# A change to a kernel

A Trainium2 kernel in Tile for eight cores. Each change is traced through the code before it is run; then its result is given, and at the end why.

## The inputs

From the reference program:

~~~python
D_MODEL = 1024
BATCH = 1
SEQ = 256
DEPTH = 1
CHUNK = 64
N_META = 16
CONV_CH = D_MODEL
CONV_WIDTH = 31
FOX_HEADS = 16
FOX_HEAD_DIM = 64
FOX_WIDTH = FOX_HEADS * FOX_HEAD_DIM
Q_BLOCK = 128
N_EXPERTS = 32
TOP_K = 4
D_EXPERT = D_MODEL
SWIGLU_ALPHA = 1.702
SWIGLU_LIMIT = 7.0
MOE_BLOCK = 256
RMS_EPS = 1e-5
LN_EPS = 1e-5
FORGET_BIAS_INIT = 3.0
OFF_GLU = 0
OFF_Q = OFF_GLU + 2 * CONV_CH
OFF_K = OFF_Q + FOX_WIDTH
OFF_V = OFF_K + FOX_WIDTH
OFF_F = OFF_V + FOX_WIDTH
OFF_GA = OFF_F + FOX_HEADS
OFF_GB = OFF_GA + D_MODEL
IN_COLS = OFF_GB + D_MODEL
kernel_name = 'hybrid_conv_fox_moe_streaming_block'
_drawn_inputs = setup_float32
def setup_float32(seed: int = 0) -> dict:
    key = jax.random.key(0)
    ks = jax.random.split(key, 24)
    f32 = jnp.float32
    nrm = lambda k, shape, s: jax.random.normal(k, shape, f32) * s
    b_in = nrm(ks[4], (DEPTH, IN_COLS), 0.02).at[:, OFF_F:OFF_GA].add(FORGET_BIAS_INIT)
    return {
        'x': nrm(ks[0], (BATCH, SEQ, D_MODEL), 1.0),
        'meta_tokens': nrm(ks[1], (N_META, D_MODEL), 1.0),
        'attn_norm_g': 1.0 + nrm(ks[2], (DEPTH, D_MODEL), 0.05),
        'w_in': nrm(ks[3], (DEPTH, D_MODEL, IN_COLS), D_MODEL ** -0.5),
        'b_in': b_in,
        'conv_w': nrm(ks[5], (DEPTH, CONV_WIDTH, CONV_CH), CONV_WIDTH ** -0.5),
        'conv_b': nrm(ks[6], (DEPTH, CONV_CH), 0.02),
        'conv_ln_g': 1.0 + nrm(ks[7], (DEPTH, CONV_CH), 0.05),
        'conv_ln_b': nrm(ks[8], (DEPTH, CONV_CH), 0.02),
        'w_conv_out': nrm(ks[9], (DEPTH, CONV_CH, D_MODEL), CONV_CH ** -0.5),
        'w_attn_out': nrm(ks[10], (DEPTH, FOX_WIDTH, D_MODEL), FOX_WIDTH ** -0.5),
        'w_mix_out': nrm(ks[11], (DEPTH, D_MODEL, D_MODEL), D_MODEL ** -0.5),
        'ffn_norm_g': 1.0 + nrm(ks[12], (DEPTH, D_MODEL), 0.05),
        'router_w': nrm(ks[13], (DEPTH, D_MODEL, N_EXPERTS), D_MODEL ** -0.5),
        'router_b': nrm(ks[14], (DEPTH, N_EXPERTS), 0.01),
        'w_gu': nrm(ks[15], (DEPTH, N_EXPERTS, D_MODEL, 2 * D_EXPERT), D_MODEL ** -0.5),
        'b_gu': nrm(ks[16], (DEPTH, N_EXPERTS, 2 * D_EXPERT), 0.01),
        'w_down': nrm(ks[17], (DEPTH, N_EXPERTS, D_EXPERT, D_MODEL), D_EXPERT ** -0.5),
        'b_down': nrm(ks[18], (DEPTH, N_EXPERTS, D_MODEL), 0.01),
        'final_norm_g': 1.0 + nrm(ks[19], (D_MODEL,), 0.05),
    }
def setup_float32(seed=0):
    import zlib
    import numpy as np
    out = dict(_drawn_inputs(seed))
    spreads = {}
    factors = {'b_gu': 8.0, 'b_down': 8.0}
    for name, (base, spread) in spreads.items():
        noise = np.random.default_rng([zlib.crc32(name.encode()), seed]).standard_normal(out[name].shape)
        drawn = base * np.exp(spread * noise) if base else spread * noise
        out[name] = __import__('jax').numpy.asarray(drawn.astype(out[name].dtype))
    for name, factor in factors.items():
        out[name] = (out[name] * factor).astype(out[name].dtype)
    return out
def setup_inputs():
    return {k: jnp.asarray(v).astype(jnp.bfloat16) for k, v in setup_float32(0).items()}
~~~

## The kernel

This version passes the check below. Parts that the changes do not touch are left out, as marked.

~~~python
import contextlib
import concourse.bass as bass
from concourse import mybir
BF = mybir.dt.bfloat16
F32 = mybir.dt.float32
OP = mybir.AluOpType
AF = mybir.ActivationFunctionType
AXL = mybir.AxisListType
GROUP = [list(range(8))]
AX = ("core_a", "core_b", "hbm")
CAP = 64
NE = 4
def input_shard_spec():
    return {
        "w_gu": (None, AX, None, None),
        "w_down": (None, AX, None, None),
        "b_gu": (None, AX, None),
        "b_down": (None, AX, None),
        "conv_w": (None, None, AX),
        "conv_b": (None, AX),
        "conv_ln_g": (None, AX),
        "conv_ln_b": (None, AX),
# ... lines 23 to 26 left out
def kernel(tc, ins, outs):
# ... lines 28 to 30 left out
    with es:
        const = es.enter_context(tc.tile_pool(name="const", bufs=1))
        wp = es.enter_context(tc.tile_pool(name="wp", bufs=8))
        sp_pid = nc.sync.partition_id()
        gp = nc.gpsimd
        mid = contextlib.ExitStack()
        early = mid.enter_context(tc.tile_pool(name="early", bufs=1))
        xt = early.tile([128, 2, 1024], BF, name="xt")
        mt = early.tile([16, 1024], BF, name="mt")
        weights = [[wp.tile([128, 8, 1024], BF, name="wt") for _ in range(3)]]
# ... lines 41 to 44 left out
        rowa = early.tile([39, 128], BF, name="rowa")
        rowb = early.tile([10, 128], BF, name="rowb")
# ... lines 47 to 50 left out
        wf = early.tile([128, 8, 2], BF, name="wf")
        bf2 = early.tile([2, 1], BF, name="bf2")
        wgrp = {}
        chain = []
        DEPTH = 4
        def sload(out, in_, throttle=True):
            d = nc.sync.dma_start(out=out, in_=in_)
            if throttle and len(chain) >= DEPTH:
                tc.add_manual_dep(d.ins, chain[-DEPTH].ins.name, mybir.DependencyInfo(mybir.DependencyClass.Sync, mybir.DependencyReason.DATA), reason="dma depth")
            chain.append(d)
        def wcols(name, off, throttle=True):
            w = early.tile([128, 8, 128], BF, name="w_" + name, tag="wg", bufs=5)
            for hf in range(2):
                sload(w[:, 4 * hf:4 * hf + 4, :], win[:, 4 * hf:4 * hf + 4, bass.ds(sp_pid * 128 + off, 128)], throttle)
            wgrp[name] = w
# ... lines 66 to 68 left out
        wcols("k", 3072, False)
        nc.sync.dma_start(out=wf[:], in_=win[:, :, bass.ds(sp_pid * 2 + 5120, 2)])
        nc.sync.dma_start(out=rowb[0:5, :], in_=b_in[0, 0:5120].rearrange("(g c) -> g c", c=1024)[:, bass.ds(sp_pid * 128, 128)])
        nc.sync.dma_start(out=rowb[5:7, :], in_=b_in[0, 5136:7184].rearrange("(g c) -> g c", c=1024)[:, bass.ds(sp_pid * 128, 128)])
        nc.sync.dma_start(out=bf2[:], in_=b_in[0, bass.ds(sp_pid * 2 + 5120, 2)].rearrange("(h o) -> h o", o=1))
        wcols("q", 2048)
        wcols("v", 4096)
        wco = const.tile([128, 8, 128], BF, name="wco")
        wao = const.tile([128, 8, 128], BF, name="wao")
        for w, nm in ((wco, "w_conv_out"), (wao, "w_attn_out")):
            for hf in range(2):
                sload(w[:, 4 * hf:4 * hf + 4, :], ins[nm][0].rearrange("(k p) c -> p k c", p=128)[:, 4 * hf:4 * hf + 4, :])
        wmix = const.tile([128, 1024], BF, name="wmix")
        sload(wmix[:], ins["w_mix_out"][0])
        wcols("ga", 5136)
        wcols("gb", 6160)
        smalls = []
        xo = const.tile([128, 256], BF, name="xo")
        for c in range(4):
            smalls.append((xo[32 * c:32 * c + 32, :], ins["x"][0].rearrange("(t r) n -> t r n", t=2)[:, bass.ds(sp_pid * 16, 16), c * 256:c * 256 + 256]))
        grow = const.tile([4, 2, 256], BF, name="grow")
        rw = const.tile([128, 8, 32], BF, name="rw")
        rbb = const.tile([32, 32], BF, name="rbb")
        bgg = const.tile([8, NE, 128], BF, name="bgg")
        bgu = const.tile([8, NE, 128], BF, name="bgu")
        bdn = const.tile([NE, 1024], BF, name="bdn")
        smalls.append((rw[:].rearrange("p (c h) e -> p c (h e)", h=2), ins["router_w"][0].rearrange("(c p h) e -> p c (h e)", c=4, h=2)))
        smalls.append((rbb[:], ins["router_b"][0].unsqueeze(0).to_broadcast([32, 32])))
        smalls.append((grow[:, 0, :], ins["ffn_norm_g"][0].rearrange("(c n) -> c n", c=4)))
        smalls.append((grow[:, 1, :], ins["final_norm_g"].rearrange("(c n) -> c n", c=4)))
        smalls.append((bgg[:], ins["b_gu"][0][:, 0:1024].rearrange("e (j p) -> j e p", p=128)))
        smalls.append((bgu[:], ins["b_gu"][0][:, 1024:2048].rearrange("e (j p) -> j e p", p=128)))
        smalls.append((bdn[:], ins["b_down"][0]))
        def wload(out, in_, throttle):
            sload(out, in_, throttle)
            if smalls and len(chain) % 2:
                o, i = smalls.pop(0)
                nc.sync.dma_start(out=o, in_=i)
        def load_expert(e, tiles, load, k0=0):
            for k in range(k0, 8):
                load(tiles[0][:, k, :], ins["w_gu"][0, e, k * 128:(k + 1) * 128, 0:1024])
            if e < NE - 1:
                for k in range(8):
                    load(tiles[1][:, k, :], ins["w_gu"][0, e, k * 128:(k + 1) * 128, 1024:2048])
            else:
                wuv = ins["w_gu"][0, e, :, 1024:2048].rearrange("(k p) c -> p k c", p=128)
                for q in range(4):
                    for hf in range(2):
# ... lines 117 to 123 left out
        for e in range(NE):
            if e > 0:
                weights.append([wp.tile([128, 8, 1024], BF, name="wt") for _ in range(3)])
            load_expert(e, weights[e], lambda o, i: wload(o, i, e < 3), 2 if e == 0 else 0)
        warm = const.tile([128, 2], F32, name="warm")
        nc.vector.memset(warm[:], 0.0)
        ident = const.tile([128, 128], BF, name="ident")
        gp.memset(ident[:], 1.0)
        gp.affine_select(out=ident[:], in_=ident[:], pattern=[[-1, 128]], compare_op=OP.is_equal, fill=0.0, base=0, channel_multiplier=1)
        onesf = const.tile([128, 128], F32, name="onesf")
        nc.vector.memset(onesf[:], 1.0)
        mhalf = const.tile([128, 3], F32, name="mhalf")
        nc.vector.memset(mhalf[:], -0.5)
        identf = const.tile([128, 128], F32, name="identf")
        gp.tensor_copy(identf[:], ident[:])
        cmask = const.tile([128, 128], BF, name="cmask")
        gp.memset(cmask[:], 0.0)
        gp.affine_select(out=cmask[:], in_=cmask[:], pattern=[[-1, 128]], compare_op=OP.is_ge, fill=-1.0e30, base=0, channel_multiplier=1)
        selh = early.tile([2, 2, 128], BF, name="selh")
        for h in range(2):
            gp.tensor_copy(selh[:, h, :], ident[0:2, h:h + 1].to_broadcast([2, 128]))
        lnw = const.tile([128, 1], BF, name="lnw")
        gp.memset(lnw[:], 1.0 / 1024)
        ones4 = early.tile([2, 272], F32, name="ones4")
        gp.memset(ones4[:], 1.0)
        for i, nm in enumerate(("conv_b", "conv_ln_g", "conv_ln_b")):
            gp.dma_start(out=rowb[7 + i:8 + i, :], in_=ins[nm][:, :])
        ps = mid.enter_context(tc.tile_pool(name="ps", bufs=2, space=bass.MemoryType.PSUM))
        BA, BB, BQ, BK, BV, BGA, BGB, CB, LG, LB = range(10)
        ET = mybir.EngineType
        order = tc.manual_schedule(engines={ET.PE, ET.Activation, ET.DVE})
        order.__enter__()
        V, A, T = nc.vector, nc.scalar, nc.tensor
        sqj = early.tile([128, 1024], BF, name="sqj")
        sqk = early.tile([128, 1024], BF, name="sqk", tag="dg")
        ssq = early.tile([128, 4], F32, name="ssq")
        gp.memset(ssq[:], 1.0)
        glu = early.tile([128, 286], BF, name="glu")
# ... lines 162 to 164 left out
        def spin(p, n):
            for _ in range(n):
                T.matmul(p[:, 0:256], ob16[:, 0:128], ob16, start=True, stop=True, skip_group_check=True)
        spin(ps.tile([128, 512], F32, name="acc"), 20)
        pra = ps.tile([128, 39], BF, name="tr")
        T.transpose(pra[:], rowa[:], ident[0:39, 0:39])
        cola = const.tile([128, 8], F32, name="cola")
        V.tensor_copy(cola[:], pra[:, 0:8])
        hcw = early.tile([128, 31], F32, name="hcw")
        V.tensor_scalar(out=hcw[:], in0=pra[:, 8:39], scalar1=0.5, scalar2=None, op0=OP.mult)
        diag = early.tile([128, 31, 128], BF, name="diag")
        def pool_diags(a, b):
            for w in range(a, b):
                gp.tensor_scalar(out=diag[:, w, :], in0=ident[:], scalar1=hcw[:, w:w + 1], scalar2=None, op0=OP.mult)
        pool_diags(0, 6)
        todo = list(range(11, 31))
        def diags(n):
            for _ in range(min(n, len(todo))):
                w = todo.pop(0)
                V.tensor_scalar(out=diag[:, w, :], in0=ident[:], scalar1=hcw[:, w:w + 1], scalar2=None, op0=OP.mult)
        xnT = early.tile([128, 8, 272], BF, name="xnT")
        for k in range(8):
            pt = ps.tile([128, 272], BF, name=("tr", "sc", "mm", "acc")[k % 4])
            ksl = slice(k * 128, (k + 1) * 128)
            T.transpose(pt[:, 0:16], mt[:, ksl], ident[0:16, 0:16])
            for t in range(2):
                T.transpose(pt[:, 16 + 128 * t:144 + 128 * t], xt[:, t, ksl], ident[:])
            if k % 2 == 0:
                V.tensor_scalar(out=xnT[:, k, :], in0=pt[:], scalar1=cola[:, k:k + 1], scalar2=None, op0=OP.mult)
# ... lines 194 to 196 left out
        V.scalar_tensor_tensor(out=sqk[:], in0=xt[:, 1, :], scalar=1.0 / 1024, in1=xt[:, 1, :], op0=OP.mult, op1=OP.mult, accum_out=ssq[:, 1:2])
        A.activation(sqj[:, 0:512], xt[:, 0, 0:512], AF.Square, scale=1.0 / 32, accum_out=ssq[:, 0:1])
        V.scalar_tensor_tensor(out=sqk[:, 0:512], in0=xt[:, 0, 512:1024], scalar=1.0 / 1024, in1=xt[:, 0, 512:1024], op0=OP.mult, op1=OP.mult, accum_out=ssq[:, 3:4])
        rst = early.tile([128, 3], F32, name="rst")
        V.tensor_scalar(out=ssq[:, 1:3], in0=ssq[:, 1:3], scalar1=1e-5, scalar2=None, op0=OP.add)
        gp.tensor_tensor(out=rst[:, 1:3], in0=ssq[:, 1:3], in1=mhalf[:, 0:2], op=OP.pow)
        V.tensor_scalar(out=ssq[:, 0:1], in0=ssq[:, 0:1], scalar1=ssq[:, 3:4], scalar2=1e-5, op0=OP.add, op1=OP.add)
        gp.tensor_tensor(out=rst[:, 0:1], in0=ssq[:, 0:1], in1=mhalf[:, 0:1], op=OP.pow)
        for w in range(6, 11):
            A.mul(diag[:, w, :], ident[:], hcw[:, w:w + 1])
        rbc = early.tile([128, 272], F32, name="rbc")
        def mm8(name, lo=0):
            w = wgrp[name]
            p = ps.tile([128, 272], F32, name="mm")
            for k in range(8):
                T.matmul(p[:, 0:272 - lo], w[:, k, :], xnT[:, k, lo:272], start=(k == 0), stop=(k == 7))
            return p
        def scaled(name, p, lo=0):
            o = early.tile([128, 272], F32, name="o_" + name, tag="o", bufs=3)
            V.tensor_tensor(out=o[:, 0:272 - lo], in0=p[:, 0:272 - lo], in1=rbc[:, lo:272], op=OP.mult)
            return o
        pb = mm8("b")
        pa = mm8("a")
        dgr = early.tile([128, 272], F32, name="dgr")
        diags(2)
        V.tensor_scalar(out=dgr[:, 144:272], in0=ident[:], scalar1=rst[:, 1:2], scalar2=None, op0=OP.mult)
        V.tensor_scalar(out=dgr[0:16, 0:16], in0=ident[0:16, 0:16], scalar1=rst[0:16, 2:3], scalar2=None, op0=OP.mult)
        diags(1)
        V.tensor_scalar(out=dgr[:, 16:144], in0=ident[:], scalar1=rst[:, 0:1], scalar2=None, op0=OP.mult)
        prb = ps.tile([128, 272], F32, name="tr")
        T.matmul(prb[:, 0:16], onesf[0:16, :], dgr[0:16, 0:16], start=True, stop=True)
        T.matmul(prb[:, 16:272], onesf[:], dgr[:, 16:272], start=True, stop=True)
        prow = ps.tile([128, 10], BF, name="tr")
        T.transpose(prow[:], rowb[:], ident[0:10, 0:10])
        pf = ps.tile([128, 272], F32, name="acc")
        for k in range(8):
            T.matmul(pf[0:2, :], wf[:, k, :], xnT[:, k, :], start=(k == 0), stop=(k == 7))
        A.copy(rbc[:], prb[:])
        diags(3)
        colv = const.tile([128, 10], F32, name="colv")
        V.tensor_copy(colv[:], prow[:])
        half = const.tile([128, 10], F32, name="half")
        V.tensor_scalar(out=half[:], in0=colv[:], scalar1=0.5, scalar2=None, op0=OP.mult)
        ob = scaled("b", pb)
        sgb = early.tile([128, 272], F32, name="sgb")
        A.activation(sgb[:], ob[:], AF.Tanh, bias=half[:, BB:BB + 1], scale=0.5)
        oa = scaled("a", pa)
        V.tensor_scalar(out=oa[:], in0=oa[:], scalar1=colv[:, BA:BA + 1], scalar2=None, op0=OP.add)
        V.scalar_tensor_tensor(out=glu[:, 14:286], in0=sgb[:], scalar=1.0, in1=oa[:], op0=OP.add, op1=OP.mult)
        pc = ps.tile([128, 256], F32, name="acc")
        diags(5)
        bff = early.tile([2, 1], F32, name="bff")
        gp.tensor_copy(bff[:], bf2[:])
        zf = early.tile([2, 272], F32, name="zf")
        V.tensor_tensor(out=zf[:], in0=pf[0:2, :], in1=rbc[0:2, :], op=OP.mult)
        V.tensor_scalar(out=zf[:], in0=zf[:], scalar1=bff[:], scalar2=None, op0=OP.add)
        za = early.tile([2, 272], F32, name="za")
# ... lines 254 to 258 left out
        V.tensor_scalar(out=zf[:], in0=zf[:], scalar1=0.0, scalar2=8.0, op0=OP.min, op1=OP.mult)
        A.activation(za[:], za[:], AF.Ln, bias=1.0)
        V.scalar_tensor_tensor(out=za[:], in0=za[:], scalar=8.0, in1=zf[:], op0=OP.mult, op1=OP.subtract)
        cum = zf
        V.tensor_tensor_scan(out=cum[:], data0=ones4[:], data1=za[:], initial=0.0, op0=OP.mult, op1=OP.add)
        ub = early.tile([128, 256], BF, name="ub")
        V.tensor_scalar(out=ub[:], in0=pc[:], scalar1=colv[:, CB:CB + 1], scalar2=None, op0=OP.add)
        usq = early.tile([128, 256], BF, name="usq")
        A.activation(usq[:], pc[:], AF.Square, bias=colv[:, CB:CB + 1])
        u = early.tile([128, 256], F32, name="u")
# ... lines 269 to 271 left out
        pst = ps.tile([128, 4], F32, name="tr")
# ... lines 273 to 276 left out
        stl = early.tile([128, 4], F32, name="stl")
        V.tensor_copy(stl[:], pst[:])
        stall = const.tile([128, 8, 4], F32, name="stall")
# ... lines 280 to 284 left out
        kT = early.tile([128, 272], BF, name="kT")
# ... lines 286 to 288 left out
        qT = early.tile([128, 256], BF, name="qT")
        V.tensor_scalar(out=qT[:], in0=oq[:, 0:256], scalar1=colv[:, BQ:BQ + 1], scalar2=None, op0=OP.add)
        chi = early.tile([2, 272], BF, name="chi")
        A.copy(chi[:], cum[:])
        clo = early.tile([2, 272], BF, name="clo")
        V.tensor_tensor(out=clo[:], in0=cum[:], in1=chi[:], op=OP.subtract)
        mx = early.tile([128, 4], F32, name="mx")
        sm = early.tile([128, 4], F32, name="sm")
        pT_A = early.tile([128, 2, 256], BF, name="pT_A")
        pT_M = early.tile([16, 2, 256], BF, name="pT_M")
        pT_B = early.tile([128, 2, 128], BF, name="pT_B")
        sps, prs = [], []
        def scores(i):
            qt, h = i // 2, i % 2
            nk = 144 + 128 * qt
            sp = ps.tile([128, 272], F32, name="sc")
# ... lines 305 to 311 left out
            p = early.tile([128, 272], BF, name="P%d" % i)
            A.activation(p[:, 0:nk], sp[:, 0:nk], AF.Exp, bias=mx[:, i:i + 1], scale=0.125, accum_out=sm[:, i:i + 1])
            prs.append(p)
        def normalise(i):
            nk = 144 + 128 * (i // 2)
            p = prs[i]
            V.reciprocal(sm[:, i:i + 1], sm[:, i:i + 1])
            V.tensor_scalar(out=p[:, 0:nk], in0=p[:, 0:nk], scalar1=sm[:, i:i + 1], scalar2=None, op0=OP.mult)
# ... lines 320 to 322 left out
        for i, (lo, n) in enumerate(((0, 16), (16, 128), (144, 128))):
            pv = ps.tile([128, 272], F32, name="mm")
            for k in range(8):
                T.matmul(pv[0:n, 0:128], xnT[:, k, lo:lo + n], wgrp["v"][:, k, :], start=(k == 0), stop=(k == 7))
            v = early.tile([128, 128], BF, name="v%d" % i)
            A.mul(v[0:n, :], pv[0:n, 0:128], rst[0:n, (2, 0, 1)[i]:(2, 0, 1)[i] + 1])
            vt.append(v)
        st = early.tile([128, 4], F32, name="st")
        V.reduce_sum(st[:], stall[:].rearrange("p r s -> p s r"), axis=AXL.X)
        msq = early.tile([128, 2], F32, name="msq")
        V.tensor_tensor(out=msq[:], in0=st[:, 0:2], in1=st[:, 0:2], op=OP.mult)
        V.tensor_tensor(out=msq[:], in0=st[:, 2:4], in1=msq[:], op=OP.subtract)
        rn = early.tile([128, 4], F32, name="rn")
        V.tensor_scalar(out=msq[:], in0=msq[:], scalar1=0.0, scalar2=1e-5, op0=OP.max, op1=OP.add)
        gp.tensor_tensor(out=rn[:, 0:2], in0=msq[:], in1=mhalf[:, 0:2], op=OP.pow)
        normalise(0)
        normalise(1)
        V.scalar_tensor_tensor(out=rn[:, 2:4], in0=st[:, 0:2], scalar=-1.0, in1=rn[:, 0:2], op0=OP.mult, op1=OP.mult)
        dg = early.tile([128, 4, 128], F32, name="dg")
# ... lines 342 to 345 left out
        tA = ps.tile([128, 2, 256], BF, name="tr")
        tM = ps.tile([16, 2, 256], BF, name="tr")
        tB = ps.tile([128, 2, 128], BF, name="mm")
        def ptrans(i):
            qt, h = i // 2, i % 2
            qs = slice(qt * 128, qt * 128 + 128)
            T.transpose(tM[:, h, qs], prs[i][:, 0:16], ident[:])
            T.transpose(tA[:, h, qs], prs[i][:, 16:144], ident[:])
            if qt == 1:
                T.transpose(tB[:, h, :], prs[i][:, 144:272], ident[:])
        ptrans(0)
        ptrans(1)
        plb = ps.tile([128, 2, 256], F32, name="acc")
# ... lines 359 to 361 left out
        V.tensor_tensor(out=u[:], in0=u[:], in1=plb[:, 0, :], op=OP.mult)
        V.tensor_tensor(out=u[:], in0=u[:], in1=plb[:, 1, :], op=OP.add)
        lth = early.tile([128, 256], F32, name="lth", tag="sgb")
        A.activation(lth[:], u[:], AF.Tanh, bias=half[:, LB:LB + 1], scale=half[:, LG:LG + 1])
        z = early.tile([128, 256], F32, name="z")
        V.tensor_scalar(out=z[:], in0=u[:], scalar1=colv[:, LG:LG + 1], scalar2=colv[:, LB:LB + 1], op0=OP.mult, op1=OP.add)
        sl = early.tile([128, 256], BF, name="sl")
        V.scalar_tensor_tensor(out=sl[:], in0=lth[:], scalar=1.0, in1=z[:], op0=OP.add, op1=OP.mult)
        sall = const.tile([128, 8, 256], BF, name="sall")
        aall = const.tile([128, 8, 256], BF, name="aall")
        def agc(dst, src, nm):
            with tc.collective(replica_groups=GROUP, shared_outs=[dst[:]], sems=1, stream=nm) as cc:
                (r,) = cc.sems
                n = cc.remote_dma_broadcast_einops(dst[:], src[:], remote_sem=r, repeat="R p f -> S p R f")
                cc.wait_inc(r, n, acquire=[dst[:]])
# ... lines 377 to 382 left out
        po = ps.tile([128, 256], F32, name="acc")
# ... lines 384 to 388 left out
        at = early.tile([128, 256], BF, name="at")
        V.tensor_scalar(out=at[:], in0=po[:], scalar1=colv[:, BV:BV + 1], scalar2=None, op0=OP.add)
        agc(aall, at, "a")
        tg = []
        for i, nm in enumerate(("ga", "gb")):
            og = scaled(nm, mm8(nm, lo=16), lo=16)
            g = const.tile([128, 256], F32, name="t" + nm)
# ... lines 396 to 400 left out
        late = mid.enter_context(tc.tile_pool(name="late", bufs=1, reuse_waits="tile"))
        ps = mid.enter_context(tc.tile_pool(name="ps2", bufs=1, space=bass.MemoryType.PSUM, reuse_waits="tile"))
        ut = late.tile([128, 128], BF, name="ut")
        gp.memset(ut[:], 1.0)
        gp.affine_select(out=ut[:], in_=ut[:], pattern=[[1, 128]], compare_op=OP.is_gt, fill=0.0, base=0, channel_multiplier=-1)
        ones = late.tile([128, 128], BF, name="ones")
        gp.memset(ones[:], 1.0)
        iota = late.tile([128, CAP], F32, name="iota")
        gp.iota(iota[:], pattern=[[1, CAP]], base=1, channel_multiplier=0, allow_small_or_imprecise_dtypes=True)
        b4 = late.tile([128, 4, 32], F32, name="b4")
        for c in range(1, 4):
            gp.tensor_tensor(out=b4[:, 0, :], in0=(identf[:, 0:32] if c == 1 else b4[:, 0, :]), in1=identf[:, 32 * c:32 * c + 32], op=OP.add)
        gp.tensor_copy(b4[:, 1:4, :], b4[:, 0:1, :].to_broadcast([128, 3, 32]))
        b4f = b4[:].rearrange("p a b -> p (a b)")
        sum32 = late.tile([128, 2, 32], BF, name="sum32")
        gp.memset(sum32[:], 0.0)
        for t in range(2):
            gp.tensor_tensor(out=sum32[:, t, 16 * t:16 * t + 16], in0=b4[:, 0, 0:16], in1=b4[:, 0, 16:32], op=OP.add)
        rwf = late.tile([128, 8, 32], F32, name="rwf")
        gp.tensor_copy(rwf[:], rw[:])
        selc = late.tile([4, 128], BF, name="selc")
        gp.memset(selc[:], 1.0)
        gp.affine_select(out=selc[:], in_=selc[:], pattern=[[1, 128]], compare_op=OP.is_ge, fill=0.0, base=0, channel_multiplier=-32)
        gp.affine_select(out=selc[:], in_=selc[:], pattern=[[-1, 128]], compare_op=OP.is_ge, fill=0.0, base=31, channel_multiplier=32)
        pA = ps.tile([128, 256], F32, name="b0")
        for k in range(8):
            nc.tensor.matmul(pA[:], wco[:, k, :], sall[:, k, :], start=(k == 0), stop=(k == 7))
        m1 = late.tile([128, 256], F32, name="m1", tag="g")
        nc.vector.scalar_tensor_tensor(out=m1[:], in0=tg[0][:], scalar=1.0, in1=pA[:], op0=OP.add, op1=OP.mult)
        pB = ps.tile([128, 256], F32, name="b1")
        for k in range(8):
            nc.tensor.matmul(pB[:], wao[:, k, :], aall[:, k, :], start=(k == 0), stop=(k == 7))
        m2 = late.tile([128, 256], F32, name="m2", tag="uu")
        nc.vector.scalar_tensor_tensor(out=m2[:], in0=tg[1][:], scalar=1.0, in1=pB[:], op0=OP.add, op1=OP.mult)
        mg = late.tile([128, 256], BF, name="mg")
        nc.vector.scalar_tensor_tensor(out=mg[:], in0=m1[:], scalar=0.5, in1=m2[:], op0=OP.mult, op1=OP.add)
        def a2a(dst, srcs, stream):
            with tc.collective(replica_groups=GROUP, shared_outs=[dst[:]], sems=1, stream=stream) as cc:
                (r,) = cc.sems
                n = 0
                for t in range(2):
                    n += cc.remote_dma_broadcast_einops(dst[:, t, :], srcs[t][:], remote_sem=r, rearrange="R (S p) n -> S (R p) n", sizes={"S": 8})
                cc.wait_inc(r, n, acquire=[dst[:]])
        def ag(dst, src, stream):
            with tc.collective(replica_groups=GROUP, shared_outs=[dst], sems=1, stream=stream) as cc:
                (r,) = cc.sems
                n = cc.remote_dma_broadcast_einops(dst, src, remote_sem=r, repeat="R (c t p) n -> S (R p) c t n", sizes={"t": 2, "p": 16})
                cc.wait_inc(r, n, acquire=[dst])
        def gather_sum(p, src):
            for t in range(2):
                for c in range(4):
                    nc.tensor.matmul(p[32 * c:32 * c + 32, :], sum32[:, t, :], src[:, t, c * 256:c * 256 + 256], start=False, stop=(t == 1), tile_position=(0, 32 * c), skip_group_check=True)
        def tok_rstd(src, tag):
            junk = late.tile([128, 256], BF, name="junk")
            sq = late.tile([128, 1], F32, name="sq" + tag)
            nc.scalar.activation(junk[:], src, AF.Square, scale=1.0 / 32, accum_out=sq[:])
            pr = ps.tile([128, 1], F32, name="b3")
            nc.tensor.matmul(pr[:], b4f, sq[:], start=True, stop=True)
            rs = late.tile([128, 1], F32, name="rs" + tag)
            nc.vector.tensor_scalar(out=sq[:], in0=pr[:], scalar1=1e-5, scalar2=None, op0=OP.add)
            gp.tensor_tensor(out=rs[:], in0=sq[:], in1=mhalf[:, 0:1], op=OP.pow)
            return rs
        mixps = []
        for t in range(2):
            mixp = late.tile([128, 1024], BF, name="mixp%d" % t)
            for hh in range(2):
                pm = ps.tile([128, 512], F32, name="b%d" % (4 + 2 * t + hh))
                nc.tensor.matmul(pm[:], mg[:, t * 128:t * 128 + 128], wmix[:, hh * 512:hh * 512 + 512], start=True, stop=True)
                if hh == 0:
                    nc.vector.tensor_scalar(out=mixp[:, 0:512], in0=pm[:], scalar1=0.5, scalar2=None, op0=OP.mult)
                else:
                    nc.scalar.mul(mixp[:, 512:1024], pm[:], 0.5)
            mixps.append(mixp)
        mixr = late.tile([128, 2, 1024], BF, name="mixr")
        a2a(mixr, mixps, "m")
        fng = late.tile([128, 2, 256], BF, name="fng")
        pfg = ps.tile([128, 2, 256], F32, name="b3")
        nc.tensor.matmul(pfg[:].rearrange("p a n -> p (a n)"), selc[:], grow[:].rearrange("c a n -> c (a n)"), start=True, stop=True)
        nc.scalar.copy(fng[:], pfg[:])
        fg = fng[:, 0, :]
        ph = ps.tile([128, 256], F32, name="b2")
        nc.tensor.matmul(ph[:], ident[:], xo[:], start=True, stop=False, skip_group_check=True)
        gather_sum(ph, mixr)
        rs = tok_rstd(ph[:], "h")
        h2f = late.tile([128, 256], F32, name="h2f")
        nc.vector.tensor_tensor(out=h2f[:], in0=ph[:], in1=fg, op=OP.mult)
        hn = late.tile([128, 256], BF, name="hn")
        nc.vector.tensor_scalar(out=hn[:], in0=h2f[:], scalar1=rs[:], scalar2=None, op0=OP.mult)
        hnall = late.tile([128, 4, 2, 256], BF, name="hnall")
        ag(hnall[:], hn[:], "h")
        h2 = late.tile([128, 256], F32, name="h2")
        nc.scalar.copy(h2[:], ph[:])
        pht = ps.tile([128, 2, 128], F32, name="b0")
        for hh in range(2):
            nc.tensor.transpose(pht[:, hh, :], h2f[:].rearrange("p (n h) -> p h n", h=2)[:, hh, :], identf[:])
        hT = late.tile([128, 2, 4, 32], F32, name="hT")
        nc.vector.tensor_copy(hT[:].rearrange("p a c b -> p (a c b)"), pht[:].rearrange("p a b -> p (a b)"))
        plg = ps.tile([32, 32], F32, name="b1")
        for hh in range(2):
            for c in range(4):
                nc.tensor.matmul(plg[:], hT[:, hh, c, :], rwf[:, c * 2 + hh, :], start=(hh + c == 0), stop=(hh == 1 and c == 3))
        lg = late.tile([32, 32], F32, name="lg")
        nc.vector.scalar_tensor_tensor(out=lg[:], in0=plg[:], scalar=rs[0:32, :], in1=rbb[:], op0=OP.mult, op1=OP.add)
        m8 = late.tile([32, 8], F32, name="m8")
        nc.vector.max(m8[:], lg[:])
        nm = late.tile([32, 1], F32, name="nm")
        nc.vector.tensor_scalar(out=nm[:], in0=m8[:, 0:1], scalar1=-1.0, scalar2=None, op0=OP.mult)
        ex = late.tile([32, 32], F32, name="ex")
        nc.scalar.activation(ex[:], lg[:], AF.Exp, bias=nm[:])
        gs = late.tile([32, 1], F32, name="gs")
        gt = late.tile([32, 32], F32, name="gt")
        nc.vector.scalar_tensor_tensor(out=gt[:], in0=lg[:], scalar=m8[:, 3:4], in1=ex[:], op0=OP.is_ge, op1=OP.mult, accum_out=gs[:])
        nc.vector.reciprocal(gs[:], gs[:])
        nc.vector.tensor_scalar(out=gt[:], in0=gt[:], scalar1=gs[:], scalar2=None, op0=OP.mult)
        gl = late.tile([128, 2, NE], F32, name="gl")
        with tc.collective(replica_groups=GROUP, shared_outs=[gl[:]], sems=1, stream="g") as cc:
# ... lines 517 to 521 left out
        mk = late.tile([128, 2, NE], BF, name="mk")
        V.tensor_scalar(out=mk[:], in0=gl[:], scalar1=0.0, scalar2=None, op0=OP.is_gt)
        pp = ps.tile([128, 3, NE], F32, name="b1")
        T.matmul(pp[:, 0, :], ut[:], mk[:, 0, :], start=True, stop=True)
        T.matmul(pp[:, 1, :], ut[:], mk[:, 1, :], start=True, stop=False)
        T.matmul(pp[:, 1, :], ones[:], mk[:, 0, :], start=False, stop=True)
        T.matmul(pp[:, 2, :], ones[:], mk[:, 0, :], start=True, stop=False)
        T.matmul(pp[:, 2, :], ones[:], mk[:, 1, :], start=False, stop=True)
        pos = late.tile([128, 2, NE], F32, name="pos")
        V.scalar_tensor_tensor(out=pos[:], in0=pp[:, 0:2, :], scalar=1.0, in1=mk[:], op0=OP.add, op1=OP.mult)
        glb = late.tile([128, 2, NE], BF, name="glb")
        gp.tensor_copy(glb[:], gl[:])
        gh = late.tile([128, 2, NE], F32, name="gh")
        gp.tensor_scalar(out=gh[:], in0=gl[:], scalar1=0.5, scalar2=None, op0=OP.mult)
        def bc(ap, n):
            return ap.unsqueeze(3).to_broadcast([128, 2, n, CAP])
        def one_hot(S, es, eng):
            n = len(es)
            eng.tensor_tensor(out=S[:], in0=iota[:].unsqueeze(1).unsqueeze(1).to_broadcast([128, 2, n, CAP]), in1=bc(pos[:, :, es[0]:es[0] + n], n), op=OP.is_equal)
        def gather(S, n, xe, banks):
            per = 2 if n > 1 else 8
            for kk in range(8 // per):
                pgx = ps.tile([128, per, n * CAP], F32, name=banks[kk])
                for j in range(per):
                    k = kk * per + j
                    for t in range(2):
                        T.matmul(pgx[:, j, :], hnall[:, k // 2, t, (k % 2) * 128:(k % 2) * 128 + 128], S[:, t].rearrange("p e c -> p (e c)"), start=(t == 0), stop=(t == 1))
                if kk % 2 == 0:
                    V.tensor_copy(xe[kk][:], pgx[:])
                else:
                    A.copy(xe[kk][:], pgx[:])
        def combine_matrix(GT, S, es, eng, bank, s0=0):
            n = len(es)
            G2 = late.tile([128, 2, n, 2, CAP], BF, name="G2")
            for d in range(2):
                eng.tensor_tensor(out=G2[:, :, :, d, :], in0=S[:, :, es[0] - s0:es[0] - s0 + n, :], in1=bc(gh[:, :, es[0]:es[0] + n], n), op=OP.mult)
            pgt = ps.tile([2 * CAP, 2, n, 128], BF, name=bank)
            for t in range(2):
                for i in range(n):
                    T.transpose(pgt[:, t, i, :], G2[:, t, i].rearrange("p d c -> p (d c)"), ident[:])
            A.copy(GT[:, :, 0:n, :], pgt[:])
        pbt = ps.tile([128, 2, NE, 8], BF, name="b0")
# ... lines 564 to 566 left out
        bT = late.tile([128, 2, NE, 8], F32, name="bT")
        A.copy(bT[:], pbt[:])
        S = late.tile([128, 2, NE, CAP], BF, name="S")
        one_hot(S, range(NE), V)
        xe = [late.tile([128, 2, NE * CAP], BF, name="xe%d" % kk) for kk in range(4)]
        gather(S, NE, xe, ["b4", "b5", "b6", "b7"])
        mcnt = late.tile([1, 1], F32, name="mcnt")
        V.reduce_max(mcnt[:], pp[0:1, 2, :], axis=AXL.X)
        over = late.tile([1, 1], mybir.dt.int32, name="over")
        V.tensor_scalar(out=over[:], in0=mcnt[:], scalar1=float(CAP), scalar2=None, op0=OP.is_gt)
        def spin_late(p, start):
            T.matmul(p, ones[:], hnall[:].rearrange("p c t n -> p (c t n)")[:, 0:384], start=start, stop=True, skip_group_check=True)
        def up_half(e, w, x, bank):
            p = ps.tile([128, 8, CAP], F32, name=bank)
            for k in range(8):
                for j in range(8):
                    T.matmul(p[:, j, :], w[:, k, j * 128:j * 128 + 128], x(k), start=(k == 0 and j == 0), stop=(k == 7), skip_group_check=True)
            return p
        def biased(p, gu, e, name):
            o = late.tile([128, 8, CAP], BF, name=name)
            V.tensor_tensor(out=o[:], in0=p[:], in1=bT[:, gu, e, :].unsqueeze(2).to_broadcast([128, 8, CAP]), op=OP.add)
            return o
        def act_gate(pg, e):
            g = biased(pg, 0, e, "g")
            V.tensor_scalar(out=g[:], in0=g[:], scalar1=7.0, scalar2=None, op0=OP.min)
            tt = late.tile([128, 8, CAP], BF, name="tt")
            A.activation(tt[:], g[:], AF.Tanh, scale=0.851)
            h = late.tile([128, 8, CAP], BF, name="h", bufs=2)
            V.scalar_tensor_tensor(out=h[:], in0=tt[:], scalar=1.0, in1=g[:], op0=OP.add, op1=OP.mult)
            return h
        def act_up(pu, h, e):
            uu = biased(pu, 1, e, "uu")
            V.tensor_scalar(out=uu[:], in0=uu[:], scalar1=7.0, scalar2=-7.0, op0=OP.min, op1=OP.max)
            act = late.tile([128, 8, CAP], BF, name="act", bufs=3)
            V.scalar_tensor_tensor(out=act[:], in0=uu[:], scalar=1.0, in1=h[:], op0=OP.add, op1=OP.mult)
            return act
        def down(pyc, act, wd, c, ks):
            for k in ks:
                d = k % 2
                T.matmul(pyc[CAP * d:CAP * d + CAP, :], act[:, k, :], wd[:, 2 * c + k // 4, (k % 4) * 256:(k % 4) * 256 + 256], start=(k < 2), stop=(k >= 6), skip_group_check=True)
        def down_all(act, wd, tag, banks):
            ys = []
            for hh in range(2):
                py = ps.tile([2 * CAP, 2, 256], F32, name=banks[hh])
                for c in range(2):
                    down(py[:, c, :], act, wd, 2 * hh + c, range(8))
                y = late.tile([2 * CAP, 512], BF, name="y%s%d" % (tag, hh))
                A.copy(y[:], py[:].rearrange("p a b -> p (a b)"))
                ys.append(y)
            return ys
        def xs(e):
            return lambda k: xe[k // 2][:, k % 2, e * CAP:e * CAP + CAP]
        def down_pair(act2, wd2, banks):
            ys = []
            for hh in range(2):
                py = ps.tile([2 * CAP, 2, 256], F32, name=banks[hh])
                for c in range(2):
                    for k in range(8):
                        for d in range(2):
                            T.matmul(py[CAP * d:CAP * d + CAP, c, :], act2[d][:, k, :], wd2[d][:, 2 * (2 * hh + c) + k // 4, (k % 4) * 256:(k % 4) * 256 + 256], start=(k == 0), stop=(k == 7), skip_group_check=True)
                y = late.tile([2 * CAP, 512], BF, name="yp%d" % hh)
                A.copy(y[:], py[:].rearrange("p a b -> p (a b)"))
                ys.append(y)
            return ys
        GT = late.tile([2 * CAP, 2, 2, 128], BF, name="GT")
        GP = late.tile([2 * CAP, 2, 128], BF, name="GP")
        accs = {}
        def combine(t, GTv, ys):
            for hh in range(2):
                T.matmul(accs[t, hh][:], GTv, ys[hh][:], start=False, stop=False, skip_group_check=True)
# ... lines 637 to 640 left out
        Gp = late.tile([128, 2, 2, CAP], BF, name="Gp")
        gp.tensor_tensor(out=Gp[:], in0=S[:, :, 0:2, :], in1=bc(gh[:, :, 0:2], 2), op=OP.mult)
        pgp = ps.tile([2 * CAP, 2, 128], BF, name="b7")
# ... lines 644 to 647 left out
        pgl = ps.tile([NE, 2, 128], BF, name="b7")
        for t in range(2):
            T.transpose(pgl[:, t, :], glb[:, t, :], ident[:])
        glT = late.tile([NE, 2, 128], BF, name="glT")
# ... lines 652 to 654 left out
        for t in range(2):
            for hh in range(2):
                accs[t, hh] = ps.tile([128, 512], F32, name=("b6", "b7", "b0", "b1")[2 * t + hh])
                T.matmul(accs[t, hh][:], glT[:, t, :], bdn[:, hh * 512:hh * 512 + 512], start=True, stop=False, skip_group_check=True)
        act2 = act_up(up_half(2, weights[2][1], xs(2), "b3"), h, 2)
        wx = [wp.tile([128, 8, 1024], BF, name="wt") for _ in range(3)]
        bx = [w[0:1].rearrange("p k c -> p (k c)") for w in (wco, wao)]
        pe = late.tile([128, 2, 1], F32, name="pe")
        ge = late.tile([128, 2, 1], F32, name="ge")
        Sx = late.tile([128, 2, CAP], BF, name="Sx")
        Gx = late.tile([128, 2, CAP], BF, name="Gx")
        GTx = late.tile([CAP, 2, 128], BF, name="GTx")
        xx = late.tile([128, 8, CAP], BF, name="xx")
        ax = late.tile([128, 8, CAP], BF, name="ax")
        gx = late.tile([CAP, 512], BF, name="gx", tag="g")
        tx = late.tile([CAP, 512], BF, name="tx", tag="tt")
        ux = late.tile([CAP, 512], BF, name="ux", tag="uu")
        yx = late.tile([CAP, 1024], BF, name="yx", tag="mixp0")
        bk = [ps.tile([128, 512], F32, name="b%d" % i) for i in (2, 4, 5)]
        flag = nc.values_load(over[0:1, 0:1], min_val=0, max_val=1)
        with tc.If(flag > 0):
            with tc.For_i(0, NE) as e:
# ... lines 677 to 684 left out
                with tc.For_i(0, 3):
# ... lines 686 to 713 left out
                    for t in range(2):
                        for hh in range(2):
                            T.matmul(accs[t, hh][:], GTx[:, t, :], yx[:, hh * 512:hh * 512 + 512], start=False, stop=False, skip_group_check=True)
        for t in range(2):
            combine(t, GP[:, t, :], yp)
        y2 = down_all(act2, weights[2][2], "2", ["b4", "b5"])
        for t in range(2):
            combine(t, GT[:, t, 0, :], y2)
        pg3 = up_half(3, weights[3][0], xs(3), "b2")
        e = NE - 1
        h3 = act_gate(pg3, e)
        act3 = late.tile([128, 8, CAP], BF, name="act", bufs=3)
        wu, x3 = weights[e][1], xs(e)
        sqv = late.tile([128, 2], F32, name="sqv")
        for q in range(4):
            pub = ps.tile([128, 512], F32, name=("b3", "b4", "b5", "b3")[q])
            pu = pub[:, 0:2 * CAP].rearrange("p (j n) -> p j n", j=2)
            for k in range(8):
                for j in range(2):
                    T.matmul(pu[:, j, :], wu[:, 2 * q + k // 4, (k % 4) * 256 + j * 128:(k % 4) * 256 + j * 128 + 128], x3(k), start=(k == 0 and j == 0), stop=(k == 7), skip_group_check=True)
                if k == 3:
                    spin_late(pub[:, 128:512], False)
            uq = late.tile([128, 2, CAP], BF, name="uq", bufs=2)
# ... lines 737 to 739 left out
            if q == 1:
                pz = ps.tile([128, 256], F32, name="b2")
                T.matmul(pz[:], identf[:], h2[:], start=True, stop=False, skip_group_check=True)
        def combine_chunk(c, y):
            mo = late.tile([128, 2, 256], BF, name="moep%d" % c)
            for t in range(2):
                av = accs[t, c // 2][:, (c % 2) * 256:(c % 2) * 256 + 256]
                T.matmul(av, GT[:, t, 1, :], y[:], start=False, stop=True, skip_group_check=True)
                if t == 0:
                    V.tensor_copy(mo[:, t, :], av)
                else:
                    A.copy(mo[:, t, :], av)
            return mo
        A.activation(sqv[:, 0:1], warm[:, 1:2], AF.Sqrt)
        ylast, moeps = None, []
        for c in range(4):
            py = ps.tile([2 * CAP, 256], F32, name="b%d" % (4 + c % 2))
# ... lines 757 to 760 left out
            if c == 0:
                pz2 = ps.tile([128, 256], F32, name="b3")
                T.matmul(pz2[:], identf[:], h2[:], start=True, stop=False, skip_group_check=True)
            ylast = late.tile([2 * CAP, 256], BF, name="ysl%d" % c)
            A.copy(ylast[:], py[:])
        parts = ((0, 3), (3, 4))
        moer = [late.tile([128, c1 - c0, 2, 256], BF, name="moer%d" % i, tag=("mixr", "hT")[i]) for i, (c0, c1) in enumerate(parts)]
        yall = [late.tile([128, c1 - c0, 2, 129], F32, name="yall%d" % i, tag=("hnall", "S")[i]) for i, (c0, c1) in enumerate(parts)]
        ysq = late.tile([128, 129], F32, name="ysq")
        acc = ysq[:, 128:129]
        yo = ysq[:].bitcast(BF)[:, 0:256]
        def exchange(i):
            c0, c1 = parts[i]
            with tc.collective(replica_groups=GROUP, shared_outs=[moer[i][:]], sems=1, stream="m2%d" % i) as cc:
                (r,) = cc.sems
                n = 0
                for c in range(c0, c1):
                    n += cc.remote_dma_broadcast_einops(moer[i][:, c - c0], moeps[c][:], remote_sem=r, rearrange="R (S p) t n -> S (R p) t n", sizes={"S": 8})
                cc.wait_inc(r, n, acquire=[moer[i][:]])
        def finish(i):
            c0, c1 = parts[i]
            for p in (pz, pz2):
                for t in range(2):
                    for c in range(c0, c1):
                        T.matmul(p[32 * c:32 * c + 32, :], sum32[:, t, :], moer[i][:, c - c0, t, :], start=False, stop=(t == 1), tile_position=(0, 32 * c), skip_group_check=True)
            rows = slice(32 * c0, 32 * c1)
            V.tensor_tensor(out=yo[rows, :], in0=pz[rows, :], in1=fng[rows, 1, :], op=OP.mult)
            junk = late.tile([128, 256], BF, name="junk")
            A.activation(junk[rows, :], pz2[rows, :], AF.Square, scale=1.0 / 32, accum_out=acc[rows, :])
            ag(yall[i][:], ysq[rows, :], "y%d" % i)
# ... lines 791 to 797 left out
        V.tensor_scalar(out=sqv[:], in0=sqv[:], scalar1=1e-5, scalar2=None, op0=OP.add)
        rsv = late.tile([128, 2], F32, name="rsv")
        for t in range(2):
            A.activation(rsv[:, t:t + 1], ssq[1][:, t], AF.Sqrt, bias=sqv[:, t:t + 1])
        yt = [late.tile([128, 1024], BF, name="yt%d" % t, tag="mixp%d" % t) for t in range(2)]
# ... lines 803 to 813 left out
~~~

## The check

Each version is built for the chip and then run in the instruction-level simulator with its race detector on. The run must end, and the outputs must be finite and agree with the reference within bounds. A version can fail by a data race, a semaphore race, a deadlock, NaN or inf, wrong values, a read of memory that it has not written, or a refusal by the build. The simulator fills memory that was never written with NaN and refuses most reads of bytes that still belong to an earlier tile. Tile gives a tile its slot at its first write; tiles of one tag take their slots in the order in which the code first writes them, while other ready work may be reordered; a deadlock over slots is found when the kernel is built. The race detector takes semaphore waits and drains, with what follows from them, as order. Queue order serves between TensorE's matmuls and transposes, except in the row-tile case below; on another engine it does not order a compute instruction's write after an earlier compute instruction's read, whatever the distance. It also counts as data races, when nothing orders them, two engines on one PSUM bank and 32-partition quadrant, reads included; two matmuls from different row tiles of one tiling mode into one bank and quadrant; and two Pool instructions in which different Q7 cores both read or both write the same 16 partitions, the cores being counted from each operand's start partition. A wait on an engine's compute instruction covers its earlier compute instructions. Most reads of SBUF or PSUM bytes last written under another tensor's name are refused, padding included.

## Change 1, to the kernel above

~~~diff
--- before.py
+++ after.py
@@ -84,15 +84,13 @@
         wcols("gb", 6160)
         smalls = []
         xo = const.tile([128, 256], BF, name="xo")
-        for c in range(4):
-            smalls.append((xo[32 * c:32 * c + 32, :], ins["x"][0].rearrange("(t r) n -> t r n", t=2)[:, bass.ds(sp_pid * 16, 16), c * 256:c * 256 + 256]))
         grow = const.tile([4, 2, 256], BF, name="grow")
         rw = const.tile([128, 8, 32], BF, name="rw")
         rbb = const.tile([32, 32], BF, name="rbb")
         bgg = const.tile([8, NE, 128], BF, name="bgg")
         bgu = const.tile([8, NE, 128], BF, name="bgu")
         bdn = const.tile([NE, 1024], BF, name="bdn")
-        smalls.append((rw[:].rearrange("p (c h) e -> p c (h e)", h=2), ins["router_w"][0].rearrange("(c p h) e -> p c (h e)", c=4, h=2)))
+        smalls.append((rw[:].rearrange("p j e -> p (j e)"), ins["router_w"][0].rearrange("(p j) e -> p (j e)", j=8)))
         smalls.append((rbb[:], ins["router_b"][0].unsqueeze(0).to_broadcast([32, 32])))
         smalls.append((grow[:, 0, :], ins["ffn_norm_g"][0].rearrange("(c n) -> c n", c=4)))
         smalls.append((grow[:, 1, :], ins["final_norm_g"].rearrange("(c n) -> c n", c=4)))
@@ -139,6 +137,9 @@
         cmask = const.tile([128, 128], BF, name="cmask")
         gp.memset(cmask[:], 0.0)
         gp.affine_select(out=cmask[:], in_=cmask[:], pattern=[[-1, 128]], compare_op=OP.is_ge, fill=-1.0e30, base=0, channel_multiplier=1)
+        dv_pid = nc.vector.partition_id()
+        selx = early.tile([128, 2, 32], BF, name="selx")
+        gp.memset(selx[:], 0.0)
         selh = early.tile([2, 2, 128], BF, name="selh")
         for h in range(2):
             gp.tensor_copy(selh[:, h, :], ident[0:2, h:h + 1].to_broadcast([2, 128]))
@@ -194,6 +195,8 @@
             else:
                 A.mul(xnT[:, k, :], pt[:], cola[:, k:k + 1])
         A.activation(sqj[0:16, :], mt[:], AF.Square, scale=1.0 / 32, accum_out=ssq[0:16, 2:3])
+        for t in range(2):
+            V.tensor_copy(selx[:, t, 16 * t:16 * t + 16], ident[:, bass.ds(dv_pid * 16, 16)])
         V.scalar_tensor_tensor(out=sqk[:], in0=xt[:, 1, :], scalar=1.0 / 1024, in1=xt[:, 1, :], op0=OP.mult, op1=OP.mult, accum_out=ssq[:, 1:2])
         A.activation(sqj[:, 0:512], xt[:, 0, 0:512], AF.Square, scale=1.0 / 32, accum_out=ssq[:, 0:1])
         V.scalar_tensor_tensor(out=sqk[:, 0:512], in0=xt[:, 0, 512:1024], scalar=1.0 / 1024, in1=xt[:, 0, 512:1024], op0=OP.mult, op1=OP.mult, accum_out=ssq[:, 3:4])
@@ -217,6 +220,10 @@
             return o
         pb = mm8("b")
         pa = mm8("a")
+        pxo = ps.tile([128, 256], F32, name="sc")
+        for t in range(2):
+            for c in range(4):
+                T.matmul(pxo[32 * c:32 * c + 32, :], selx[:, t, :], xt[:, t, c * 256:c * 256 + 256], start=(t == 0), stop=(t == 1), tile_position=(0, 32 * c), skip_group_check=True)
         dgr = early.tile([128, 272], F32, name="dgr")
         diags(2)
         V.tensor_scalar(out=dgr[:, 144:272], in0=ident[:], scalar1=rst[:, 1:2], scalar2=None, op0=OP.mult)
@@ -240,6 +247,7 @@
         ob = scaled("b", pb)
         sgb = early.tile([128, 272], F32, name="sgb")
         A.activation(sgb[:], ob[:], AF.Tanh, bias=half[:, BB:BB + 1], scale=0.5)
+        A.copy(xo[:], pxo[:])
         oa = scaled("a", pa)
         V.tensor_scalar(out=oa[:], in0=oa[:], scalar1=colv[:, BA:BA + 1], scalar2=None, op0=OP.add)
         V.scalar_tensor_tensor(out=glu[:, 14:286], in0=sgb[:], scalar=1.0, in1=oa[:], op0=OP.add, op1=OP.mult)
@@ -417,7 +425,10 @@
         for t in range(2):
             gp.tensor_tensor(out=sum32[:, t, 16 * t:16 * t + 16], in0=b4[:, 0, 0:16], in1=b4[:, 0, 16:32], op=OP.add)
         rwf = late.tile([128, 8, 32], F32, name="rwf")
-        gp.tensor_copy(rwf[:], rw[:])
+        selr = late.tile([128, 4, 128], BF, name="selr", tag="G2")
+        gp.memset(selr[:], 0.0)
+        for m in range(4):
+            gp.tensor_copy(selr[:, m, :].rearrange("p (i q) -> p i q", q=4)[:, :, m], b4[:, 0, :])
         selc = late.tile([4, 128], BF, name="selc")
         gp.memset(selc[:], 1.0)
         gp.affine_select(out=selc[:], in_=selc[:], pattern=[[1, 128]], compare_op=OP.is_ge, fill=0.0, base=0, channel_multiplier=-32)
@@ -478,6 +489,11 @@
         nc.tensor.matmul(pfg[:].rearrange("p a n -> p (a n)"), selc[:], grow[:].rearrange("c a n -> c (a n)"), start=True, stop=True)
         nc.scalar.copy(fng[:], pfg[:])
         fg = fng[:, 0, :]
+        for c in range(4):
+            prw = ps.tile([128, 2, 32], F32, name="b%d" % (4 + c))
+            for m in range(4):
+                nc.tensor.matmul(prw[:].rearrange("p h e -> p (h e)"), selr[32 * c:32 * c + 32, m, :], rw[32 * c:32 * c + 32, 2 * m:2 * m + 2, :].rearrange("p h e -> p (h e)"), start=(m == 0), stop=(m == 3), tile_position=(32 * c, 0), skip_group_check=True)
+            nc.scalar.copy(rwf[:, 2 * c:2 * c + 2, :], prw[:])
         ph = ps.tile([128, 256], F32, name="b2")
         nc.tensor.matmul(ph[:], ident[:], xo[:], start=True, stop=False, skip_group_check=True)
         gather_sum(ph, mixr)
@@ -519,6 +535,9 @@
             cc.wait_inc(r, n, acquire=[gl[:]])
         order = tc.manual_schedule(engines={ET.PE, ET.Activation, ET.DVE})
         order.__enter__()
+        idle = ps.tile([128, 512], F32, name="b2")
+        for _ in range(14):
+            T.matmul(idle[:], ones[:], wmix[:, 0:512], start=True, stop=True, skip_group_check=True)
         mk = late.tile([128, 2, NE], BF, name="mk")
         V.tensor_scalar(out=mk[:], in0=gl[:], scalar1=0.0, scalar2=None, op0=OP.is_gt)
         pp = ps.tile([128, 3, NE], F32, name="b1")
@@ -731,7 +750,7 @@
             for k in range(8):
                 for j in range(2):
                     T.matmul(pu[:, j, :], wu[:, 2 * q + k // 4, (k % 4) * 256 + j * 128:(k % 4) * 256 + j * 128 + 128], x3(k), start=(k == 0 and j == 0), stop=(k == 7), skip_group_check=True)
-                if k == 3:
+                if 1 <= k <= 3:
                     spin_late(pub[:, 128:512], False)
             uq = late.tile([128, 2, CAP], BF, name="uq", bufs=2)
             V.tensor_tensor(out=uq[:], in0=pu, in1=bT[:, 1, e, 2 * q:2 * q + 2].unsqueeze(2).to_broadcast([128, 2, CAP]), op=OP.add)
~~~

### Trace

1. The hunks, in order.
 (a) The four `xo` DMAs leave `smalls`, and the `rw` load changes row order.
 (b) `dv_pid`, plus `selx` [128,2,32] BF in `early`, zeroed on Pool.
 (c) Two DVE copies from `ident` at a register offset into `selx`.
 (d) `pxo`, tag `sc` of `ps`, eight column-tiled matmuls.
 (e) `A.copy(xo[:], pxo[:])`.
 (f) `selr` [128,4,128] BF under tag `G2`, one memset and four Pool copies, replacing the Pool copy into `rwf`.
 (g) `prw` in b4 to b7, sixteen row-tiled matmuls, four ACT copies into `rwf`.
 (h) `idle` in b2, fourteen matmuls.
 (i) `spin_late` runs at k = 1, 2, 3 instead of 3.

2. Hunk (a), the list. `smalls` had 4+7 entries and now has 7. `wload` tests `if smalls and len(chain) % 2`, so a shorter list only empties earlier. No semaphore is hand-written there. `grow`, `rbb`, `bgg`, `bgu` and `bdn` keep their entries. The new `rw` load puts row 8p+j at partition p, slot j: 128·8 = 1024 rows, and both sides are [128,256]. Every `rw` byte is written.

3. Hunks (b), (c). Who fills `selx`? `gp.memset(selx[:], 0.0)` writes all 64 columns, then DVE overwrites columns 16t to 16t+15 of plane t. Same tile, two engines: Tile orders the overlap. The source `ident[:, bass.ds(dv_pid * 16, 16)]` spans columns 0–15 for core 0, 48–63 for core 3, 112–127 for core 7, all inside 128. The register belongs to the vector engine, and a vector instruction uses it. Both operands are SBUF bf16 at even byte addresses and start at partition 0. `ident` is written by Pool long before and never altered. Plane t therefore has a 1 at (p, 16t+r) exactly when p = 16·pid+r.

4. Hunk (d), values. `pxo[32c+16t+r, n]` receives `xt[16·pid+r, t, 256c+n]`. The transposes put `xt[:, t, ksl]` at columns 16+128t onward, so partition p of plane t is token 128t+p. The removed DMA took `(t r) n -> t r n` at rows 16·pid onward, columns 256c onward, into partitions 32c+16t+r. The two agree, and one nonzero product per element makes the bf16 result exact.
 Does `start=(t == 0)` with t outermost destroy another quadrant's sum? At t=0, c=0..3 each start in their own quadrant; at t=1 each accumulates. The Trainium skill's PSUM page measures that `first_mm` clears the bank only over the quadrants written, so c=3's start leaves quadrants 0–2 alone. All four are column tiles of one row group with K=128, so no row-tile collision arises.

5. Slots for `pxo`. `sc` has two buffers: `pt` for k=1 and k=5 used them, both evacuated by `A.mul` into `xnT`. `pxo` takes the next slot in rotation, and `scores` tiles follow. PE order is pb, pa, pxo, prb. `pxo` needs `selx`, whose DVE copies follow the even `xnT` scalings and depend on nothing from pxo. ACT's order is copy `rbc`, tanh, copy `xo`; the tanh needs `ob`, which needs pb and rbc. PE work ahead of those needs nothing from ACT's `xo` copy. A later `sp` waits on that copy, which comes earlier on ACT. No cycle appears. `scores` is partly left out, but its `sp` allocation line is printed.

6. Hunk (e). `xo` is [128,256] in `const`; ACT writes all of it, and its only printed reader is the `ph` matmul, much later. The Tile dependency covers it.

7. Hunk (f), values. After the c loop, `b4[P,0,i]` is 1 when P mod 32 = i. The copy sets `selr[P, m, 4i+m] = b4[P,0,i]`, shapes [128,32] on both sides, remaining bytes zero. All Pool operands start at partition 0, so each Q7 core stays on its own 16 partitions. For chunk c, `prw[p,h,e]` sums over P in 32c..32c+31 and m: the only hit is P = 32c+p//4, m = p mod 4, giving `rw[P, 2m+h]`, row 8(32c+p//4)+2(p mod 4)+h = 256c+2p+h. Check p=0: 256c+h. p=5, h=1: 8(32c+1)+3 = 256c+11, and 2·5+1 = 11. p=127, h=1: 256c+248+7 = 256c+255. This is the old layout of `rwf[:, 2c+h, :]`, so the logits keep their operand exactly.

8. Tag `G2`. `selr` takes 4·128·2 = 1024 bytes; `G2` with n=2 takes 2·2·2·64·2 = 1024. The `combine_matrix` calls lie in omitted lines, but `GT` holds at most n=2; if n were 1 the slot grows by only 512 bytes. `G2` is first written after `selr` in code order, and the slot change waits for the prw matmuls. Both d halves of `G2` are written, so no stale bytes of `selr` are read.

9. Hunk (g), collisions. Could row tiles 0, 32, 64 and 96 meet in one bank? Each c has its own tile: c=0 b4, c=1 b5, c=2 b6, c=3 b7, and all four m of one bank share one row tile. That meets the row-tile warning of the Trainium skill's PSUM page. Within a bank m=0 starts and m=3 stops, 64 fp32 columns. The operands start at partition 32c, matching `tile_position=(32 * c, 0)`, with K=32, M=128 and output from partition 0: legal, bf16 in, fp32 out. Earlier occupants are the four `pm` tiles, whose DVE or ACT evacuations release them; later occupants, `pgx`, wait on the ACT copies. ACT reading b4 while PE writes b5 involves different banks.

10. `rwf` is now written by four ACT copies of [128,2,32], covering slots 0–7. `plg` reads slots 2c+hh; all are covered, in fp32 like `hT`.

11. Hunk (h). b2's earlier tile is `ph`, read by the Square, by `h2f` and by the `h2` copy; `idle` waits for their release. None needs anything from after the manual schedule starts. Sources are `ones` (memset on Pool) and `wmix[:, 0:512]`, a `const` tile loaded whole and not reused; `bx` borrows `wco` and `wao` only. Nobody reads `idle`, and a later b2 tile is ordered after its last matmul.

12. Hunk (i). At k=0, j=0 `start` clears the bits of the whole bank. The k=1 spin overwrites columns 128–511; k=2 and k=3 accumulate there. `pu` is columns 0–127, so the spins never touch the answer. `hnall` is still live: `yall0` under its tag is first written by the `ag` in `finish(0)` afterwards, and the last spin remains k=3.

13. No fault was found. The riskiest access is the row-tiled build of `rwf`; the line `name="b%d" % (4 + c)` closes it by giving each row tile its own bank, and the index check in step 7 closes its values. The residual doubt is the builder's handling of the vector register offset. The forecast is a pass.

Verdict before the run: it passes the check (chance of passing: 86 in 100).

### Result

The version passed the check.

## Why change 1 passed

A near version failed with a data race:

~~~text
concourse.bass_interp.WorkerRaceCondition: Worker process crashed during simulation: 1 (exit code 1), 4 (exit code 1), 6 (exit code 1), 7 (exit code 1), 8 (exit code 1)
[cut]
~~~

From that version to this one:

~~~diff
--- before.py
+++ after.py
@@ -490,9 +490,9 @@
         nc.scalar.copy(fng[:], pfg[:])
         fg = fng[:, 0, :]
-        prw = ps.tile([128, 4, 64], F32, name="b6")
         for c in range(4):
+            prw = ps.tile([128, 2, 32], F32, name="b%d" % (4 + c))
             for m in range(4):
-                nc.tensor.matmul(prw[:, c, :], selr[32 * c:32 * c + 32, m, :], rw[32 * c:32 * c + 32, 2 * m:2 * m + 2, :].rearrange("p h e -> p (h e)"), start=(m == 0), stop=(m == 3), tile_position=(32 * c, 0), skip_group_check=True)
-        nc.scalar.copy(rwf[:].rearrange("p (c h) e -> p c (h e)", h=2), prw[:])
+                nc.tensor.matmul(prw[:].rearrange("p h e -> p (h e)"), selr[32 * c:32 * c + 32, m, :], rw[32 * c:32 * c + 32, 2 * m:2 * m + 2, :].rearrange("p h e -> p (h e)"), start=(m == 0), stop=(m == 3), tile_position=(32 * c, 0), skip_group_check=True)
+            nc.scalar.copy(rwf[:, 2 * c:2 * c + 2, :], prw[:])
         ph = ps.tile([128, 256], F32, name="b2")
         nc.tensor.matmul(ph[:], ident[:], xo[:], start=True, stop=False, skip_group_check=True)
~~~

The fragile place is the new router gather, because its sixteen matmuls use four row tiles: `tile_position=(32 * c, 0)` with operands `selr[32 * c:32 * c + 32, m, :]`. Every output covers all 128 partitions, so each touches every quadrant of its bank. In the passing version `prw = ps.tile([128, 2, 32], F32, name="b%d" % (4 + c))` sits inside the c loop, so row tiles 0, 32, 64 and 96 write b4, b5, b6 and b7. Only the four m matmuls of one row tile share a bank, and the queue orders those.

The near version held one `prw` of [128, 4, 64] in b6 and wrote `prw[:, c, :]`: four row tiles in one bank and the same quadrants, at disjoint columns. Its run ended in `WorkerRaceCondition`. The message names no pair, but the differing lines make consecutive c groups the likely one. The rule is the check's own, queue order serves between TensorE's matmuls and transposes "except in the row-tile case below", and the Trainium skill's PSUM page states the same hazard: different row tiles may not access one bank at once, and software must keep them apart. Disjoint columns do not help.

The page measures error 1004 at four or more fp32 columns per matmul; these write 64. The near version on a chip: not run.

The trace in hindsight. The forecast was right. Step 9 decided it: it asked whether row tiles 0, 32, 64 and 96 meet in one bank and listed b4 to b7, and step 13 named the same line. Steps 4 and 7 recount correctly, for instance 8(32c+1)+3 = 256c+11. Step 8 did not see the `combine_matrix` calls and rested on `GT` for n; step 5 did not see all of `scores`. The pass settles, for the simulator, the doubt about the vector register offset in `ident[:, bass.ds(dv_pid * 16, 16)]` and the shared `G2` tag.

To carry over. When a change adds matmuls with different row positions in `tile_position`, list the PSUM bank of each row tile; outputs with common quadrants and one tiling mode need a separate bank per row tile, or a wait or an explicit drain between them, even if their columns are disjoint.
